# A change to a kernel

A Trainium2 kernel in raw Bass. Each change is traced through the code before it is run; then its result is given, and at the end why.

## The inputs

From the reference program:

~~~python
D_MODEL = 1024
BATCH = 1
SEQ = 256
DEPTH = 2
DEC_BATCH = 8
DEC_SEQ = 1
PAST_LEN = 2048
PAGE_SIZE = 128
RWKV_HEADS = 8
RWKV_HEAD_DIM = 64
RWKV_WIDTH = RWKV_HEADS * RWKV_HEAD_DIM
DECAY_LORA = 64
ICLR_LORA = 64
GATE_LORA = 128
GN_EPS = 64e-5
MLA_HEADS = 8
QK_NOPE_DIM = 64
QK_ROPE_DIM = 32
V_HEAD_DIM = 64
MLA_WIDTH = MLA_HEADS * V_HEAD_DIM
Q_LORA = 256
KV_LORA = 128
ROPE_THETA = 10000.0
MLA_SCALE = (QK_NOPE_DIM + QK_ROPE_DIM) ** -0.5
Q_BLOCK = 128
RWKV_PROJ = 3 * RWKV_WIDTH + DECAY_LORA + ICLR_LORA + GATE_LORA
MLA_PROJ = Q_LORA + KV_LORA + QK_ROPE_DIM
IN_PROJ = RWKV_PROJ + MLA_PROJ
MIX_WIDTH = RWKV_WIDTH + MLA_WIDTH
N_MEM = 256
MEM_HEADS = 4
MEM_HEAD_DIM = D_MODEL // MEM_HEADS
D_FF = 2816
RMS_EPS = 1e-6
kernel_name = 'hymba_rwkv7_mla_macaron_step'
~~~

The reference program's inputs, by name, type and shape:

~~~text
x_prompt: float32 [1, 256, 1024]
x_sample: float32 [8, 1, 1024]
cache_ckv: float32 [2, 160, 128, 128]
cache_krope: float32 [2, 160, 128, 32]
state_wkv: float32 [2, 8, 8, 64, 64]
state_shift: float32 [2, 8, 1792]
cache_mem_k: float32 [2, 8, 256, 4, 256]
cache_mem_v: float32 [2, 8, 256, 4, 256]
page_table: int32 [8, 16]
mem_prompt: float32 [1, 256, 1024]
norm_ffn1: float32 [2, 1024]
ffn1_w_gate: float32 [2, 1024, 2816]
ffn1_w_up: float32 [2, 1024, 2816]
ffn1_w_down: float32 [2, 2816, 1024]
norm_mix: float32 [2, 1024]
w_in: float32 [2, 1024, 2208]
shift_mu: float32 [2, 1792]
rwkv_w0: float32 [2, 512]
rwkv_w_up: float32 [2, 64, 512]
rwkv_a0: float32 [2, 512]
rwkv_a_up: float32 [2, 64, 512]
rwkv_g_up: float32 [2, 128, 512]
rwkv_k_k: float32 [2, 512]
rwkv_k_a: float32 [2, 512]
rwkv_r_k: float32 [2, 8, 64]
rwkv_gn_w: float32 [2, 512]
rwkv_gn_b: float32 [2, 512]
mla_q_norm: float32 [2, 256]
mla_w_uq: float32 [2, 256, 768]
mla_kv_norm: float32 [2, 128]
mla_w_uk: float32 [2, 128, 8, 64]
mla_w_uv: float32 [2, 128, 8, 64]
w_out: float32 [2, 1024, 1024]
norm_cross: float32 [2, 1024]
norm_mem: float32 [2, 1024]
mem_w_q: float32 [2, 1024, 1024]
mem_w_k: float32 [2, 1024, 1024]
mem_w_v: float32 [2, 1024, 1024]
mem_w_o: float32 [2, 1024, 1024]
norm_ffn2: float32 [2, 1024]
ffn2_w_gate: float32 [2, 1024, 2816]
ffn2_w_up: float32 [2, 1024, 2816]
ffn2_w_down: float32 [2, 2816, 1024]
norm_final: float32 [1024]
~~~

## The kernel

This version passes the check below. Parts that the changes do not touch are left out, as marked.

~~~python
from contextlib import ExitStack
import numpy as np
import concourse.bass as bass
from concourse import mybir
ALU = mybir.AluOpType
ACT = mybir.ActivationFunctionType
AX = mybir.AxisListType
F32 = mybir.dt.float32
I32 = mybir.dt.int32
P = 128
DEPTH, D, SEQ, NS = 2, 1024, 256, 8
NT = SEQ + NS
# ... lines 13 to 15 left out
H, HD = 8, 64
NJ = H // 2
# ... lines 18 to 24 left out
CHUNK = 64
LEVELS = 6
MH, MD, NM = 4, 256, 256
MLA_SCALE = (NOPE + ROPE) ** -0.5
MEM_SCALE = MD ** -0.5
RMS_EPS, GN_EPS = 1e-6, 64e-5
# ... lines 31 to 33 left out
for _name, _tiles in (("ffn1", 8), ("mix", 8), ("cross", 8), ("ffn2", 8), ("mem", 8), ("mu", 14), ("w0", 4),
                      ("a0", 4), ("k_k", 4), ("k_a", 4), ("r_k", 4), ("gn_w", 4), ("gn_b", 4), ("q_norm", 2),
                      ("kv_norm", 1)):
    VEC[_name] = (sum(t for _, t in VEC.values()), _tiles)
NV = sum(t for _, t in VEC.values())
# ... lines 39 to 45 stand in the diff
for _name, _cols in (("uq_nope", QT * NJ * P), ("uq_rope", QT * 2 * P), ("uk", NJ * CL), ("uv", H * HD),
                     ("wa_up", H * HD), ("g_up", H * HD)):
    SW[_name] = (sum(t for _, t in SW.values()), _cols)
NSW = sum(t for _, t in SW.values())
# ... lines 50 to 52 left out
SP_PAGES = 16
# ... lines 54 to 59 stand in the diff
        self.name, self.sem, self.unit, self.where = name, sem, unit, where
        self.base, self.per = total
        self.count = {"before": 0, "layer": 0, "after": 0}
    def by(self, instruction, times=1):
        instruction.then_inc(self.sem, self.unit)
        self.count[self.where["phase"]] += times
# ... lines 66 to 68 left out
    def at(self, k):
        phase = self.where["phase"]
        if phase == "before":
            return self.sem, self.unit * k
        if phase == "after":
# ... lines 74 to 93 stand in the diff
    def __init__(self, engine, done):
        self.engine, self.done = engine, done
# ... lines 96 to 102 stand in the diff
        self.tensor, self.at, self.end = tensor, start, end
    def take(self, *dims, parts=P):
        n = int(np.prod(dims))
        assert self.at + n <= self.end, (self.at, n, self.end)
        ap = self.tensor[0:parts, self.at:self.at + n]
        self.at += n
        if len(dims) > 1:
            names = "abcd"[:len(dims)]
            ap = ap.rearrange(f"p ({' '.join(names)}) -> p {' '.join(names)}",
                              **{x: d for x, d in zip(names[1:], dims[1:])})
        return ap
def build(nc, t, totals):
    ctx = ExitStack()
    where = {"phase": "before", "layer": 0}
    signals, milestones = {}, {}
# ... lines 118 to 124 stand in the diff
            signals[name] = Signal(name, ctx.enter_context(nc.semaphore(name)), totals.get(name, (0, 0)), where, unit)
        return signals[name]
    def sbuf(name, shape, dtype=F32):
        return ctx.enter_context(nc.sbuf_tensor(name, shape, dtype))
    with ctx:
        ctx.enter_context(nc.allow_non_contiguous_dma("small strided pieces"))
        bank = [ctx.enter_context(nc.psum_tensor(f"bank{i}", [P, 512], F32)) for i in range(8)]
# ... lines 132 to 144 left out
        small = sbuf("small", [P, NSW])
        spare = sbuf("spare", [P, 1])
        page_table = sbuf("page_table", [1, NS * JS], I32)
        ARENA = 25140
        arena = sbuf("arena", [P, ARENA])
        vec_dram = nc.dram_tensor("sample_vectors", (6, NS, H * HD), F32, kind="Internal").ap()
        out_dram = nc.dram_tensor("sample_outputs", (NS, H * HD), F32, kind="Internal").ap()
        def c(name, *dims):
            at, n = CON[name]
            ap = con[:, at:at + n]
            return ap if not dims else ap.rearrange("p (a b) -> p a b", a=dims[0])
        def v(name, k=0):
            at, _ = VEC[name]
            return vec[:, at + k:at + k + 1]
        def sw(name, **dims):
            at, n = SW[name]
            ap = small[:, at:at + n]
            return ap.rearrange(f"p ({' '.join(dims)}) -> p {' '.join(dims)}", **dims) if dims else ap
        ident = c("ident")
# ... lines 164 to 169 left out
        MIX = r.at
# ... lines 171 to 211 left out
        Bt = r.take(NJ, SEQ)
# ... lines 213 to 216 left out
        tok = [r.take(4, 512) for _ in range(2)]
        MB = [r.take(2, NJ, 2, CHUNK) for _ in range(2)]
        MK = [r.take(2, NJ, 2, CHUNK) for _ in range(2)]
        Ml = [r.take(H, CHUNK) for _ in range(2)]
        X = [r.take(H, CHUNK) for _ in range(2)]
        XT = [r.take(H, CHUNK) for _ in range(2)]
        dcm = [r.take(NJ, P) for _ in range(4)]
        wstat = r.take(NT)
# ... lines 225 to 230 stand in the diff
        r = Region(ring_b[:].rearrange("p u k n -> p (u k n)"), 0, 2 * KF * P)
        logw = r.take(NJ, NT)
        cum = r.take(NJ, SEQ)
        iclr = r.take(NJ, NT)
        kk = r.take(NJ, NT)
        w1 = r.take(NJ, NT)
        svb = r.take(6, HD)
        r = Region(ring_a[:].rearrange("p u g k n -> p (u g k n)"), 0, 4 * KD * P)
        S = r.take(32, HD)
# ... lines 240 to 243 left out
        sv_tok = Region(r.tensor, 0, 3 * NT).take(NJ * P)
        svv = r.take(32)
        skk = r.take(32)
# ... lines 247 to 257 stand in the diff
                return record[b % RECORDS][:, 4 * g:4 * g + 4, :]
            if b % RECORDS == 2:
                home = ring_c[:].rearrange("p s n -> p (s n)") if g < 3 else hT[:].rearrange("p k n -> p (k n)")
            else:
                home = ring_a[:].rearrange("p u g k n -> p (u g k n)") if g < 3 else small[:]
            at = 4 * REC * (g if g < 3 else 0)
            return home[:, at:at + 4 * REC].rearrange("p (j f) -> p j f", j=4)
        def load_page(engine, loaded, layer, b, j, at, times=1):
# ... lines 266 to 281 left out
        oT = mixT[:, 0:NJ, :]
# ... lines 283 to 287 left out
        def mm(out, lhsT, rhs, start=True, stop=True):
            return nc.tensor.matmul(out, lhsT, rhs, start=start, stop=stop)
        def tp(out, in_, n=P):
            return nc.tensor.transpose(out, in_, ident[0:n, 0:n])
        kept = {}
        def wait_apart(engine, *waits):
            for s, value in waits:
                engine.wait_ge(s, value)
            if engine.engine in kept:
                engine.reg_alu(kept[engine.engine], kept[engine.engine], 16 * 3, ALU.bitwise_and)
# ... lines 298 to 304 left out
        def _(sp):
# ... lines 306 to 334 left out
            def blocks(layer):
                for n in range(C_BLOCKS):
                    if n == C_OUT:
                        for b in range(2, NS):
                            sp.wait_ge(*(signal("pv_ready").at(b - 3) if b > 3 else signal("proj_ready").at(18)))
# ... lines 340 to 348 left out
                        sp.wait_ge(*signal("pv_ready").at(7))
# ... lines 350 to 369 left out
        def _(pool):
            chain = Chain(pool, signal("pool_step"))
# ... lines 372 to 375 left out
            with pool.Fori(0, DEPTH) as layer:
# ... lines 377 to 385 left out
                wait_apart(pool, signal("shifted").at(RW))
                stored.by(pool.dma_start(t["o_shift"][layer], shift_out))
                wait_apart(pool, signal("sv_tok_ready").at(1))
# ... lines 389 to 397 left out
                wait_apart(pool, signal("pv_ready").at(NS))
# ... lines 399 to 413 left out
                    chain(nc.gpsimd.tensor_tensor(XT[T], XT[T], mask(c("eye")), ALU.add), signal("xt_begun"))
# ... lines 415 to 426 left out
                wait_apart(pool, signal("z_out").at(4))
                stored.by(pool.dma_start(t["o_wkv"][layer], Z[4].rearrange("p (j v) -> p j v", j=NJ)))
                wait_apart(pool, stored.at(5))
                wait_apart(pool, signal("rwkv_ready").at(4))
# ... lines 431 to 437 stand in the diff
                    signal(f"mem_v_loaded{b}").by(
# ... lines 439 to 450 left out
        def _(pe):
            def sum_squares(into=6, memory=False):
                signal("sumsq_ready").by(mm(bank[into][:, 0:NT], ones[:], mem_squares if memory else squares))
            def keep_warm(times, n=7):
                for _ in range(times):
                    mm(bank[n][:, 0:NT], ones[:], con[:, 0:NT])
# ... lines 457 to 499 left out
            def project(first, tile, n, rhs, ready, width=NT, h=None):
                blk = first + tile // 2
# ... lines 502 to 510 left out
            def gate(n):
# ... lines 512 to 520 left out
            def key_norm(j):
                if j == 0:
                    pe.wait_ge(*signal("kk_squared").at(1))
# ... lines 524 to 528 left out
            def mixing():
# ... lines 530 to 582 left out
                spread = bank[7][:, 0:H * NS].rearrange("p (a g b) -> p a g b", a=2, g=4)
                for g in range(4):
                    last = mm(spread[:, :, g, :], sel[:, g, :], qr[:, :, SEQ:NT])
                signal("qs_ready").by(last)
                attention()
                uv = sw("uv")
                pe.wait_ge(*signal("olat_out").at(len(UNITS)))
                pe.wait_ge(*signal("sample_out").at(1))
                for j in range(NJ):
                    for o0 in (0, 1):
                        h = 2 * j + o0
                        last = mm(bank[j][HD * o0:HD * o0 + HD, 0:NT], uv[:, h * HD:h * HD + HD], olat[:, h, :])
                    signal("omla_ready").by(last)
            def attention():
# ... lines 597 to 606 left out
                def prompt_turn(u):
                    pe.wait_ge(*signal("prob_ready").at(u + 1))
                    if u:
                        pe.wait_ge(*signal("prob_t_out").at(u))
# ... lines 611 to 613 left out
                def prompt_values(u):
                    qt = UNITS[u][0]
                    pe.wait_ge(*signal("prob_t_out").at(u + 1))
                    if u:
                        pe.wait_ge(*signal("olat_out").at(u))
# ... lines 619 to 662 left out
                units = len(UNITS)
                pe.wait_ge(*signal("qs_out").at(1))
                pe.wait_ge(*signal("qlat_out").at(H))
                for m in range(NS + LAG):
# ... lines 667 to 681 left out
                    if b == 6:
                        new = bank[6][0:NS, 0:H * NS]
                        mm(new, ckv[:, SEQ:NT], qlat[:, :, SEQ:NT], True, False)
                        mm(new, kr[:, SEQ:NT], qr_group[:, 0], False, True)
                        signal("snew_ready").by(tp(bank[6][0:NS, 128:128 + CL], ckv[:, SEQ:NT]))
                wait_apart(pe, signal("s_exp_ready").at(NS))
# ... lines 688 to 694 stand in the diff
                pe.wait_ge(*signal("s_picked").at(1))
# ... lines 696 to 703 left out
            def rwkv():
                keep_warm(10)
# ... lines 706 to 736 stand in the diff
                return [(j, o, cc) for j in range(NJ) for o in range(2) for cc in range(2)]
            def rows_of(cc):
                return slice(CHUNK * cc, CHUNK * cc + CHUNK)
            def cols_of(m):
                return slice(CHUNK * m, CHUNK * m + CHUNK)
            def solve():
# ... lines 743 to 774 left out
                wait_apart(pe, signal("at_out").at(2))
# ... lines 776 to 781 stand in the diff
                            wait_apart(pe, signal("tok_out").at(e - 2))
# ... lines 783 to 792 left out
                for n in range(1, LEVELS):
                    for T in range(2):
# ... lines 795 to 797 left out
                        if n == 1:
                            wait_apart(pe, signal("tok_out" if T == 0 else "mk_out").at(1))
# ... lines 800 to 805 left out
                    for T in range(2):
                        k = 2 * (n - 1) + T + 1
                        wait_apart(pe, signal("y_out").at(k))
                        if n == 1:
                            wait_apart(pe, signal("tok_out").at(2))
# ... lines 811 to 820 left out
                        for j, o, cc in each_tile():
                            m = NJ * o + j
                            last = mm(bank[3 * T + 2][rows_of(cc), cols_of(m)], Y[T][rows_of(cc), cols_of(m)],
                                      XT[T][rows_of(cc), m, :])
# ... lines 825 to 831 stand in the diff
                            start=h == 0, stop=True)
                    for j, o, cc in each_tile():
                        m, h = NJ * o + j, 2 * j + o
                        last = mm(bank[3 * T + 1 + cc][rows_of(o), cols_of(j)], tok[T][rows_of(cc), 0, cols_of(h)],
                                  XT[T][rows_of(cc), m, :])
                    signal("wt_ready").by(last)
            def chunks():
                def outputs(n):
                    T, cc = n // 2, n % 2
                    out = bank[3 * T + 1 + cc]
                    if n:
                        for j in range(NJ):
                            add(out[:, cols_of(j)], Z[n][:, j * P:j * P + P], AR[:, j, 1, 64 * n:64 * n + 64], start=j == 0)
                    for j in range(NJ):
                        for o in range(2):
                            h = 2 * j + o
                            add(out[rows_of(o), cols_of(j)], U[T][rows_of(cc), cols_of(h)],
                                MB[T][rows_of(cc), o, j, 1, :], start=n == 0 and j == 0)
# ... lines 850 to 893 stand in the diff
                        pe.wait_ge(*signal("mix_added").at(n - 3))
                        half(n, 0)
                    signal("mix_ready").by(half(n, 1))
            def cross():
# ... lines 898 to 908 left out
                units = [(qt, hp) for hp in range(2) for qt in range(2)]
# ... lines 910 to 965 left out
                pe.wait_ge(*signal("memg_ready").at(1))
# ... lines 967 to 1026 left out
        def _(act):
            chain = Chain(act, signal("act_step"))
            def run(out, in_, func=ACT.Copy, done=None, **more):
                chain(nc.scalar.activation(out, in_, func, **more), signal(done) if done else None)
            def root(ap):
                k = signal("root_ready").count[where["phase"]] + 1
                act.wait_ge(*signal("inverse_ready").at(k))
                run(ap, ap, ACT.Sqrt, "root_ready")
# ... lines 1035 to 1044 left out
            def mixing():
# ... lines 1046 to 1051 left out
                act.wait_ge(*signal("shifted").at(1))
                run(lora[0:64, :], p[0:64, 12, :], ACT.Tanh, "lora_ready")
                run(lora[64:P, :], p[64:P, 12, :], ACT.Copy, "lora_ready")
                for i in range(2 * NJ):
                    act.wait_ge(*signal("wa_ready").at(i + 1))
                    run((iclr if i % 2 else w1)[:, i // 2, :], bank[6 + i % 2][:, 0:NT], done="wa_out")
                    if i == 5:
                        act.wait_ge(*signal("kk_raw").at(1))
                        run(w2.rearrange("p a b -> p (a b)"), kk.rearrange("p a b -> p (a b)"), ACT.Square, "kk_squared")
                for j in range(NJ):
                    run(w1[:, j, :], w1[:, j, :], ACT.Sigmoid, bias=v("w0", j),
                        done="decay_ready" if j == NJ - 1 else None)
# ... lines 1064 to 1069 stand in the diff
                for h in range(H):
                    act.wait_ge(*signal("qlat_ready").at(h + 1))
                    run(qlat[:, h, :], bank[h % 4][:, 0:NT], done="qlat_out")
                def exponentials(u):
# ... lines 1074 to 1076 left out
                    for i in range(nh):
                        row = prob[:, u % 2, i * n:i * n + n]
# ... lines 1079 to 1095 left out
                units = len(UNITS)
                for m in range(NS + LAG):
# ... lines 1098 to 1100 left out
                    if b == NS - 1:
                        act.wait_ge(*signal("sv_turned").at(1))
# ... lines 1103 to 1107 left out
                    if b >= 0:
                        act.wait_ge(*signal("pv_ready").at(b + 1))
# ... lines 1110 to 1112 left out
                    if m == 4:
                        root(w2.rearrange("p a b -> p (a b)"))
                    if m == 5:
                        act.wait_ge(*signal("logw_ready").at(1))
# ... lines 1117 to 1122 stand in the diff
            def rwkv():
                act.wait_ge(*signal("sample_out").at(1))
                act.wait_ge(*signal("stored").at(3))
                for T in range(2):
                    cols = slice(T * P, T * P + P)
# ... lines 1128 to 1152 left out
                for T in range(2):
# ... lines 1154 to 1173 stand in the diff
                root(mem_r)
                def rows(n):
                    return m_rows[:, 2 * n:2 * n + 2, :].rearrange("p b m -> p (b m)")
                def exponentials(u):
                    act.wait_ge(*signal("m_max_ready").at(u + 1))
                    for i in range(2):
                        cols = slice(i * NM, i * NM + NM)
# ... lines 1181 to 1192 left out
                act.wait_ge(*signal("ms_less_max").at(1))
# ... lines 1194 to 1242 left out
        def _(dve):
            chain = Chain(dve, signal("dve_step"))
            def out_of(done):
                return signal(done) if done else None
            def tt(out, a, b, op, done=None):
                chain(nc.vector.tensor_tensor(out, a, b, op), out_of(done))
            def ts(out, a, s1, op0, s2=None, op1=None, done=None):
                if op1 is None:
                    chain(nc.vector.tensor_scalar(out, a, s1, None, op0), out_of(done))
                else:
                    chain(nc.vector.tensor_scalar(out, a, s1, s2, op0, op1), out_of(done))
            def stt(out, a, s, b, op0, op1, done=None):
                chain(nc.vector.scalar_tensor_tensor(out=out, in0=a, scalar=s, in1=b, op0=op0, op1=op1), out_of(done))
            def copy(out, a, done=None):
                chain(nc.vector.tensor_copy(out, a), out_of(done))
# ... lines 1258 to 1267 left out
            def flat(ap):
                return ap.rearrange("p a b -> p (a b)")
            def root_of_inverse(ap):
                k = signal("inverse_ready").count[where["phase"]] + 1
                chain(nc.vector.reciprocal(ap, ap), signal("inverse_ready"))
                dve.wait_ge(*signal("root_ready").at(k))
# ... lines 1274 to 1305 left out
            def mixing():
# ... lines 1307 to 1355 left out
                dve.wait_ge(*signal("ckv_turned").at(1))
# ... lines 1357 to 1362 left out
                dve.wait_ge(*signal("qs_ready").at(1))
# ... lines 1364 to 1389 left out
                def prepare(m):
# ... lines 1391 to 1393 left out
                    if m == 4:
                        dve.wait_ge(*signal("decay_ready").at(1))
                        ts(flat(logw), flat(w1), -DECAY_C, ALU.mult, done="logw_ready")
                        for j in range(NJ):
                            chain(nc.vector.tensor_tensor_scan(cum[:, j, :], c("keep"), logw[:, j, 0:SEQ], 0.0,
                                                               ALU.mult, ALU.add))
                    if m == 5:
                        dve.wait_ge(*signal("iclr_ready").at(1))
                        for j in range(NJ):
                            ts(w1[:, j, :], iclr[:, j, :], -1.0, ALU.add, v("k_a", j), ALU.mult)
                        dve.wait_ge(*signal("root_ready").at(signal("inverse_ready").count["layer"]))
                        tt(flat(kk), flat(kk), flat(w2), ALU.mult)
                        stt(flat(kc), flat(w1), 1.0, flat(kc), ALU.add, ALU.mult)
                    if m == 6:
# ... lines 1408 to 1410 left out
                        dve.wait_ge(*signal("sv_decay").at(1))
                        copy(sv[:, :, 0, :], rr[:, :, SEQ:NT], "sv_ready")
                units = len(UNITS)
                for m in range(NS + LAG):
# ... lines 1415 to 1421 left out
                    if b >= 0:
                        dve.wait_ge(*signal("pt_ready").at(b + 1))
                        if b >= 2:
                            dve.wait_ge(*signal("pv_ready").at(b - 1))
# ... lines 1426 to 1431 left out
                    if b == 6:
                        dve.wait_ge(*signal("snew_ready").at(1))
# ... lines 1434 to 1440 left out
                dve.wait_ge(*signal("stats_turned").at(1))
# ... lines 1442 to 1445 left out
                dve.wait_ge(*signal("s_shares").at(1))
# ... lines 1447 to 1451 left out
                tt(s_fresh, over(s_best, NS, NS, H), last_dim(ident[0:NS, 0:NS], NS, NS, H), ALU.mult)
                dve.wait_ge(*signal("weights_turned").at(1))
                tt(s_pick, over(c("pick"), P, NS, H), last_dim(bank[2][:, 2 * P:2 * P + NS], P, NS, H), ALU.mult,
# ... lines 1455 to 1460 stand in the diff
                def by_key(n):
# ... lines 1462 to 1482 left out
            def rwkv():
                dve.wait_ge(*signal("omla_out").at(NJ))
                dve.wait_ge(*signal("stored").at(3))
                for T in range(2):
                    cols = slice(T * P, T * P + P)
                    tt(dex[:, :, cols], cum[:, :, cols], logw[:, :, cols], ALU.subtract, "decays")
                for T in range(2):
                    cols = slice(T * P, T * P + P)
                    dve.wait_ge(*signal("decays_ready").at(T + 1))
# ... lines 1492 to 1497 stand in the diff
                        tt(MB[T][:, o].rearrange("p j a t -> p j (a t)"),
                           bank[4 * T + o][:, 0:512].rearrange("p (j n) -> p j n", j=NJ),
                           over(c("mb"), P, NJ, 2 * CHUNK), ALU.mult, "mb_out" if o else None)
# ... lines 1501 to 1508 left out
                for T in range(2):
                    cols = slice(T * P, T * P + P)
# ... lines 1511 to 1519 left out
                for n in range(1, LEVELS):
                    for T in range(2):
                        k = 2 * (n - 1) + T + 1
                        if n < LEVELS - 1:
                            dve.wait_ge(*signal("x_ready").at(k))
                            tt(flat(X[T]), flat(X[T]), bank[3 * T + 1][:, 0:512], ALU.subtract, "x_out")
                        dve.wait_ge(*signal("xt_ready").at(k))
                        tt(flat(XT[T]), flat(XT[T]), bank[3 * T + 2][:, 0:512], ALU.subtract, "xt_out")
                    for i in range(2 * n - 2, min(2 * n, 9)):
                        step_samples(i)
# ... lines 1530 to 1535 stand in the diff
                    if n:
                        dve.wait_ge(*signal("u_ready").at(n))
# ... lines 1538 to 1570 stand in the diff
                    dve.wait_ge(*signal("mix_ready").at(n + 1))
                    tt(xT[:, n, :], xT[:, n, :], bank[4 + n % 4][:, 0:NT], ALU.add, "mix_added")
                    ts(hx[:, n, :], xT[:, n, :], v("cross", n), ALU.mult, done="h_ready")
                    add_square(xT[:, n, :], squares, n % 2)
            def cross():
# ... lines 1576 to 1617 left out
                dve.wait_ge(*signal("ms_exp_ready").at(1))
# ... lines 1619 to 1652 left out
            where["phase"] = "after"
            stats(1, rstd[:])
# ... lines 1655 to 1661 stand in the diff
        at, n = CON[name]
        con[:, at:at + n] = a.reshape(P, n)
    i = np.arange(P)
    row, col = i[:, None], i[None, :]
# ... lines 1666 to 1684 left out
    put("lvl", np.stack(lvl, 1))
# ... lines 1686 to 1691 stand in the diff
    from concourse.bass_utils import run_bass_kernel_spmd
    a = {k: np.asarray(v) for k, v in inputs.items()}
    L = DEPTH
    def cols(w, n):
# ... lines 1696 to 1737 left out
    totals = {}
    for _ in range(2):
# ... lines 1740 to 1743 left out
        totals = build(nc, t, totals)
# ... lines 1745 to 1756 left out
    return tuple(np.ascontiguousarray(o) for o in out)
~~~

## The check

Each version is built for the chip and then run in the instruction-level simulator with its race detector on. The run must end, and the outputs must be finite and agree with the reference within bounds. A version can fail by a data race, a semaphore race, a deadlock, NaN or inf, wrong values, a read of memory that it has not written, or a refusal by the build. The simulator fills memory that was never written with NaN and refuses most reads of bytes that still belong to an earlier tile.

## Change 1, to the kernel above

~~~diff
--- before.py
+++ after.py
@@ -39,7 +39,7 @@
 CON = {}
 for _name, _cols in (("ident", P), ("blk", P), ("rot", P), ("sel", 4 * P), ("cos", NT), ("sin", NT),
                      ("causal", P), ("pick", H), ("mk", 2 * CHUNK), ("mb", 2 * CHUNK), ("lvl", LEVELS * CHUNK), ("neg0", CHUNK), ("eye", CHUNK),
-                     ("keep", SEQ)):
+                     ("keep", SEQ), ("cen", P), ("sum8", NJ * H), ("bc8", NJ * P)):
     CON[_name] = (sum(t for _, t in CON.values()), _cols)
 NC_ = sum(t for _, t in CON.values())
 SW = {}
@@ -54,6 +54,7 @@
 RECORDS = 4
 LAG = 0
 MIXED = [12, 13, 4, 5, 6, 7, 0, 1, 2, 3, 8, 9, 10, 11]
+EARLY = 3 * CHUNK
 UNITS = [(0, 0, 4), (0, 4, 4)] + [(1, h, 2) for h in range(0, H, 2)]
 class Signal:
     def __init__(self, name, sem, total, where, unit):
@@ -74,20 +75,21 @@
             return self.sem, self.unit * (self.base + DEPTH * self.per + k)
         return self.sem, self.where["layer"] * (self.unit * self.per) + (k + self.base) * self.unit
 class Milestone:
-    def __init__(self, shared, place):
-        self.shared, self.place = shared, place
+    def __init__(self, shared, places):
+        self.shared, self.known, self.places = shared, places, []
     def by(self, instruction):
         self.shared.by(instruction)
-        self.place = self.shared.count["layer"]
+        self.places.append(self.shared.count["layer"])
     def at(self, k):
-        return self.shared.at(self.place)
+        places = self.places if len(self.places) >= k else self.known
+        return self.shared.at(places[k - 1] if places else 1)
 MILESTONES = {
-    "tensor_milestones": "ckv_turned qs_ready snew_ready stats_turned weights_turned sv_turned so_turned gn_mean bonus_ready gn_var "
-                         "gate_up",
+    "tensor_milestones": "ckv_turned qs_ready snew_ready stats_turned weights_turned sv_turned so_turned gate_up gn_centred gn_variance gn_spread "
+                         "bonus_ready",
     "vector_milestones": "cq_ready ckv_ready kr_ready qs_out s_gaps s_weights s_picked kk_raw logw_ready sv_ready state_ready so_ready so_out "
-                         "rkr_ready centred bonus_out memg_ready ms_less_max "
+                         "rkr_ready gn_scaled gn_inverse bonus_out memg_ready ms_less_max "
                          "ms_prob_ready",
-    "scalar_milestones": "kk_squared decay_ready iclr_ready sv_decay sv_tok_ready s_shares gd_ready gn_squared gate_out ms_exp_ready",
+    "scalar_milestones": "kk_squared decay_ready iclr_ready sv_decay sv_tok_ready s_shares gd_ready gate_out gn_squared gn_rooted ms_exp_ready",
 }
 MILESTONE_OF = {name: shared for shared, names in MILESTONES.items() for name in names.split()}
 class Chain:
@@ -96,7 +98,7 @@
     def __call__(self, instruction, signal=None):
         signal = signal or self.done
         signal.by(instruction)
-        events = 1 if isinstance(signal, Milestone) else signal.count[signal.where["phase"]]
+        events = len(signal.places) if isinstance(signal, Milestone) else signal.count[signal.where["phase"]]
         self.engine.wait_ge(*signal.at(events))
 class Region:
     def __init__(self, tensor, start, end):
@@ -118,7 +120,7 @@
     def signal(name):
         if name in MILESTONE_OF:
             if name not in milestones:
-                milestones[name] = Milestone(signal(MILESTONE_OF[name]), totals.get(name, 1))
+                milestones[name] = Milestone(signal(MILESTONE_OF[name]), totals.get(name, []))
             return milestones[name]
         if name not in signals:
             unit = 16 if "loaded" in name or "spread" in name or name == "stored" else 1
@@ -225,6 +227,8 @@
         Y = [dinv.rearrange("p j t -> p (j t)")[:, 512 * T:512 * T + 512] for T in range(2)]
         U = [Kt.rearrange("p j t -> p (j t)")[:, 512 * T:512 * T + 512] for T in range(2)]
         G = [dex.rearrange("p j t -> p (j t)")[:, 512 * T:512 * T + 512] for T in range(2)]
+        squared = Bt.rearrange("p j t -> p (j t)")
+        Zd = G[0]
         WT = [Ml[n // 2].rearrange("p m t -> p (m t)")[:, 256 * (n % 2):256 * (n % 2) + 256] for n in range(4)]
         Z = [None] + [a.rearrange("p m t -> p (m t)") for a in X]
         Z += [dinv.rearrange("p j t -> p (j t)")[:, 512 * T:512 * T + 512] for T in range(2)]
@@ -247,11 +251,8 @@
         so = r.take(32)
         lora = Region(r.tensor, r.at, r.end).take(NT)
         so_tok = r.take(NJ * P)
-        r = Region(arena, MIX, ARENA)
-        gate = r.take(NJ, NT)
-        bonus = r.take(NJ, NT)
-        e1 = r.take(NJ, NT)
-        e2 = r.take(NJ, NT)
+        gate, bonus = w1, small[:, 0:NJ * NT].rearrange("p (j t) -> p j t", j=NJ)
+        r8 = wstat[0:H, :]
         mixT = hT
         def pages(b, g):
             if b % RECORDS < 2:
@@ -431,7 +432,7 @@
                 for b in range(4, NS):
                     signal(f"mem_k_loaded{b}").by(
                         pool.dma_start(mem_slot(b), t["mem_k"][layer, b].rearrange("p a b -> p (a b)")))
-                wait_apart(pool, signal("rwkv_mixed").at(NJ))
+                wait_apart(pool, signal("rwkv_mixed").at(2))
                 signal("mem_loaded").by(pool.dma_start(memg, t["mem"]))
                 for b in range(NS):
                     wait_apart(pool, signal("mem_k_used").at(b + 1))
@@ -688,7 +689,12 @@
                 pe.wait_ge(*signal("pt_out").at(NS))
                 tp(bank[2][0:NS, 0:P], s_bias)
                 signal("stats_turned").by(tp(bank[2][0:NS, P:2 * P], s_sum))
-                keep_warm(4, 6)
+                pe.wait_ge(*signal("prob_t_out").at(units))
+                pe.wait_ge(*signal("olat_out").at(units))
+                pe.wait_ge(*signal("gd_ready").at(1))
+                for j in range(NJ):
+                    last = mm(bank[2 * j + 1 if j < 3 else 6][:, 0:NT], sw("g_up")[:, j * P:j * P + P], p[:, 13, :])
+                signal("gate_up").by(last)
                 wait_apart(pe, signal("s_weights").at(1))
                 signal("weights_turned").by(
                     tp(bank[2][:, 2 * P:2 * P + NS], s_wide.rearrange("p g r h -> p (g r h)"), NS))
@@ -706,31 +712,6 @@
                 pe.wait_ge(*signal("omla_out").at(NJ))
                 solve()
                 chunks()
-                keep_warm(2)
-                wait_apart(pe, signal("so_loaded").at(1))
-                wait_apart(pe, signal("rwkv_out").at(4))
-                for j in range(NJ):
-                    last = tp(bank[5][:, j * NS:j * NS + NS], so_tok[0:NS, j * P:j * P + P], NS)
-                signal("so_turned").by(last)
-                pe.wait_ge(*signal("so_out").at(1))
-                pe.wait_ge(*signal("z_out").at(4))
-                for j in range(NJ):
-                    last = mm(bank[j][:, 0:NT], c("blk"), oT[:, j, :])
-                signal("gn_mean").by(last)
-                pe.wait_ge(*signal("rkr_ready").at(1))
-                for j in range(NJ):
-                    last = mm(bank[4 + j][:, 0:NT], c("blk"), e1[:, j, :])
-                signal("bonus_ready").by(last)
-                pe.wait_ge(*signal("gn_squared").at(1))
-                pe.wait_ge(*signal("centred").at(1))
-                for j in range(NJ):
-                    last = mm(bank[j][:, 0:NT], c("blk"), e2[:, j, :])
-                signal("gn_var").by(last)
-                pe.wait_ge(*signal("bonus_out").at(1))
-                pe.wait_ge(*signal("gd_ready").at(1))
-                for j in range(NJ):
-                    last = mm(bank[4 + j][:, 0:NT], sw("g_up")[:, j * P:j * P + P], wstat)
-                signal("gate_up").by(last)
             def add(out, lhsT, rhs, start=False, stop=False):
                 return nc.tensor.matmul(out, lhsT, rhs, start=start, stop=stop, skip_group_check=True)
             def each_tile():
@@ -776,6 +757,14 @@
                 turn(1, 0, 6)
                 turn(1, 3, 7)
                 def between(n):
+                    if n >= 4:
+                        wait_apart(pe, signal("rkr_ready").at(1))
+                        for i in range(2):
+                            if n == 5:
+                                wait_apart(pe, signal("bonus_out").at(i + 1))
+                            else:
+                                wait_apart(pe, signal("tok_out").at(9 + i))
+                            signal("bonus_ready").by(mm(bank[6 + i][:, 0:NT], c("blk"), bonus[:, 2 * (n - 4) + i, :]))
                     for i in range(2):
                         e = 2 * n + 3 + i
                         if n < 4:
@@ -825,7 +814,6 @@
                         signal("xt_ready").by(last)
                 for T in range(2):
                     wait_apart(pe, signal("xt_out").at(2 * (LEVELS - 2) + T + 1))
-                    wait_apart(pe, signal("tok_out").at(9 + T))
                     for j, o, cc in each_tile():
                         m, h = NJ * o + j, 2 * j + o
                         add(bank[3 * T][rows_of(cc), cols_of(h)], XT[T][rows_of(cc), m, :], G[T][rows_of(cc), cols_of(h)],
@@ -850,44 +838,94 @@
                             last = add(out[rows_of(o), cols_of(j)], tok[T][rows_of(cc), 3, cols_of(h)],
                                        MK[T][rows_of(cc), o, j, 1, :], stop=True)
                     signal("rwkv_ready").by(last)
+                def columns(late):
+                    return slice(EARLY, NT) if late else slice(0, EARLY)
+                def centred(late):
+                    n = columns(late)
+                    width = n.stop - n.start
+                    for j in range(NJ):
+                        b, at = (3, j * width) if late else (j // 2, j % 2 * width)
+                        last = mm(bank[b][:, at:at + width], c("cen"), oT[:, j, n])
+                    signal("gn_centred").by(last)
+                def variance(late):
+                    n = columns(late)
+                    width = n.stop - n.start
+                    wait_apart(pe, signal("gn_squared").at(2 if late else 1))
+                    sums = c("sum8", NJ)
+                    for j in range(NJ):
+                        last = mm(bank[0 if late else 2][0:H, 0:width], sums[:, j, :],
+                                  squared[:, j * width:j * width + width], j == 0, j == NJ - 1)
+                    signal("gn_variance").by(last)
+                def spread(late):
+                    n = columns(late)
+                    width = n.stop - n.start
+                    wait_apart(pe, signal("gn_rooted").at(2 if late else 1))
+                    back = c("bc8", NJ)
+                    for j in range(NJ):
+                        b, at = (1, j * width) if late else ((2, 7)[j // 2], j % 2 * width)
+                        last = mm(bank[b][:, at:at + width], back[0:H, j, :], r8[:, n])
+                    signal("gn_spread").by(last)
+                def new_keys(n):
+                    T, cc = n // 2, n % 2
+                    for j in range(NJ):
+                        js = slice(j * P, j * P + P)
+                        add(bank[6][:, js], tok[T][rows_of(cc), 2, js], tok[T][rows_of(cc), 3, js], start=j == 0)
+                def state(n):
+                    T, cc = n // 2, n % 2
+                    for j in range(NJ):
+                        js = slice(j * P, j * P + P)
+                        last = add(bank[6][:, js], tok[T][rows_of(cc), 1, js], U[T][rows_of(cc), js], stop=True)
+                    signal("z_ready").by(last)
                 for n in range(4):
                     T, cc = n // 2, n % 2
-                    z = bank[6]
                     if n:
-                        keep_warm(2)
                         wait_apart(pe, signal("z_out").at(n))
                         wait_apart(pe, signal("wt_out").at(T + 1))
                         for j in range(NJ):
                             last = add(bank[3 * T][rows_of(cc), j * P:j * P + P], WT[n][:, cols_of(j)],
                                        Z[n][:, j * P:j * P + P], stop=True)
                         signal("u_ready").by(last)
-                    for j in range(NJ):
-                        js = slice(j * P, j * P + P)
-                        add(z[:, js], tok[T][rows_of(cc), 2, js], tok[T][rows_of(cc), 3, js], start=j == 0)
-                    if n:
-                        for j in range(NJ):
-                            js = slice(j * P, j * P + P)
-                            add(z[:, js], ident, Z[n][:, js])
-                        outputs(n - 1)
-                    wait_apart(pe, signal("u_out").at(n + 1))
-                    for j in range(NJ):
-                        js = slice(j * P, j * P + P)
-                        last = add(z[:, js], tok[T][rows_of(cc), 1, js], U[T][rows_of(cc), js], stop=True)
-                    signal("z_ready").by(last)
-                    if n == 0:
-                        wait_apart(pe, signal("wt_out").at(2))
+                    else:
+                        wait_apart(pe, signal("bonus_out").at(4))
+                    if n < 3:
+                        new_keys(n)
+                        wait_apart(pe, signal("u_out").at(n + 1))
+                        state(n)
+                        if n == 0:
+                            wait_apart(pe, signal("wt_out").at(2))
+                        outputs(n)
+                wait_apart(pe, signal("rwkv_out").at(3))
+                centred(False)
+                wait_apart(pe, signal("so_loaded").at(1))
+                for j in range(NJ):
+                    last = tp(bank[7][:, j * NS:j * NS + NS], so_tok[0:NS, j * P:j * P + P], NS)
+                signal("so_turned").by(last)
+                wait_apart(pe, signal("u_out").at(4))
                 outputs(3)
+                variance(False)
+                wait_apart(pe, signal("rwkv_out").at(4))
+                wait_apart(pe, signal("so_out").at(1))
+                centred(True)
+                new_keys(3)
+                wait_apart(pe, signal("gn_scaled").at(1))
+                variance(True)
+                state(3)
+                spread(False)
+                spread(True)
             def mix_out():
                 def half(n, half):
                     w = block_of(C_OUT + n // 2).rearrange("p (u k n) -> p u k n", u=2, k=KD)
                     for j in range(NJ):
                         k = j if half else NJ + j
-                        if half:
-                            pe.wait_ge(*signal("rwkv_mixed").at(j + 1))
+                        if half and j == 0:
+                            pe.wait_ge(*signal("rwkv_mixed").at(2))
                         last = mm(bank[4 + n % 4][:, 0:NT], w[:, n % 2, k, :], mixT[:, k, :], k == NJ, k == NJ - 1)
                     return last
-                pe.wait_ge(*signal("gate_out").at(1))
                 for n in range(4):
+                    if n == 2:
+                        pe.wait_ge(*signal("z_out").at(4))
+                    if n == 3:
+                        pe.wait_ge(*signal("rwkv_mixed").at(1))
                     half(n, 0)
                 for n in range(KD):
                     if n >= 4:
@@ -1064,6 +1102,8 @@
                 for j in range(NJ):
                     run(iclr[:, j, :], iclr[:, j, :], ACT.Sigmoid, bias=v("a0", j),
                         done="iclr_ready" if j == NJ - 1 else None)
+                act.wait_ge(*signal("shifted").at(2))
+                run(p[:, 13, :], p[:, 13, :], ACT.Sigmoid, done="gd_ready")
                 for j in range(NJ + 2):
                     act.wait_ge(*signal("q_ready").at(j + 1))
                     run(qn[:, j, :] if j < NJ else qr_raw[:, j - NJ, :], bank[j][:, 0:NT], done="q_out")
@@ -1117,6 +1157,9 @@
                         run(sv[:, :, 1, :], logw[:, :, SEQ:NT], ACT.Exp, "sv_decay")
                 act.wait_ge(*signal("s_gaps").at(1))
                 run(s_share.rearrange("p a h -> p (a h)"), s_share.rearrange("p a h -> p (a h)"), ACT.Exp, "s_shares")
+                act.wait_ge(*signal("gate_up").at(1))
+                for j in range(NJ):
+                    run(gate[:, j, :], bank[2 * j + 1 if j < 3 else 6][:, 0:NT], done="gate_out" if j == NJ - 1 else None)
                 for j in range(NJ):
                     act.wait_ge(*signal("omla_ready").at(j + 1))
                     run(mixT[:, NJ + j, :], bank[j][:, 0:NT], done="omla_out")
@@ -1154,20 +1197,23 @@
                     act.wait_ge(*signal("wt_ready").at(T + 1))
                     for cc in range(2):
                         run(WT[2 * T + cc], bank[3 * T + 1 + cc][:, 0:256], done="wt_out" if cc else None)
+                run(spare[:, 0:1], spare[:, 0:1], ACT.Sqrt)
                 for n in range(4):
                     act.wait_ge(*signal("rwkv_ready").at(n + 1))
                     run(oT[:, :, 64 * n:64 * n + 64], bank[3 * (n // 2) + 1 + n % 2][:, 0:256].rearrange("p (j t) -> p j t", j=NJ),
                         done="rwkv_out")
-                act.wait_ge(*signal("z_out").at(4))
-                run(wstat, p[:, 13, :], ACT.Sigmoid, "gd_ready")
-                act.wait_ge(*signal("centred").at(1))
-                act.wait_ge(*signal("bonus_ready").at(1))
-                run(e2.rearrange("p a b -> p (a b)"), oT_flat, ACT.Square, "gn_squared")
-                act.wait_ge(*signal("gate_up").at(1))
-                for j in range(NJ):
-                    run(gate[:, j, :], bank[4 + j][:, 0:NT], done="gate_out" if j == NJ - 1 else None)
-                run(spare[:], spare[:], ACT.Sqrt)
-                root(e2.rearrange("p a b -> p (a b)"))
+                    if n == 2:
+                        act.wait_ge(*signal("gn_centred").at(1))
+                        for i in range(2):
+                            run(squared[:, 2 * EARLY * i:2 * EARLY * i + 2 * EARLY], bank[i][:, 0:2 * EARLY], ACT.Square,
+                                "gn_squared" if i else None)
+                late = NJ * (NT - EARLY)
+                act.wait_ge(*signal("gn_centred").at(2))
+                act.wait_ge(*signal("gn_variance").at(1))
+                run(squared[:, 0:late], bank[3][:, 0:late], ACT.Square, "gn_squared")
+                for n, cols in enumerate((slice(0, EARLY), slice(EARLY, NT))):
+                    act.wait_ge(*signal("gn_inverse").at(n + 1))
+                    run(r8[:, cols], r8[:, cols], ACT.Sqrt, "gn_rooted")
             oT_flat = oT.rearrange("p a b -> p (a b)")
             def cross():
                 root_of_norm()
@@ -1455,6 +1501,10 @@
                    "s_picked")
                 dve.wait_ge(*signal("s_mixed").at(1))
                 copy(olat[:, :, SEQ:NT], bank[0][:, 0:NS * H].rearrange("p (b h) -> p h b", b=NS), "sample_out")
+                dve.wait_ge(*signal("pv_ready").at(NS))
+                tt(flat(bonus), flat(rr), flat(kc), ALU.mult)
+                for j in range(NJ):
+                    ts(bonus[:, j, :], bonus[:, j, :], v("r_k", j), ALU.mult, done="rkr_ready" if j == NJ - 1 else None)
             rr, kc, vv = p[:, 0:NJ, :], p[:, NJ:2 * NJ, :], p[:, 2 * NJ:3 * NJ, :]
             def step_samples(s):
                 full = [P, 32, HD]
@@ -1492,6 +1542,32 @@
                     tt(AR[:, :, 0, cols], kk[:, :, cols], dex[:, :, cols], ALU.mult)
                     tt(AR[:, :, 1, cols], rr[:, :, cols], din[:, :, cols], ALU.mult)
                     tt(Bt[:, :, cols], iclr[:, :, cols], dinv[:, :, cols], ALU.mult, "operands_ready")
+                def group_norm():
+                    early, late = slice(0, EARLY), slice(EARLY, NT)
+                    dve.wait_ge(*signal("so_turned").at(1))
+                    copy(oT[:, :, SEQ:NT], bank[7][:, 0:NJ * NS].rearrange("p (a b) -> p a b", a=NJ), "so_out")
+                    for i in range(2):
+                        js = slice(2 * i, 2 * i + 2)
+                        dve.wait_ge(*signal("gn_squared").at(1))
+                        tt(oT[:, js, early], bank[i][:, 0:2 * EARLY].rearrange("p (j t) -> p j t", j=2), gate[:, js, early],
+                           ALU.mult, "gn_scaled" if i else None)
+                    dve.wait_ge(*signal("gn_variance").at(1))
+                    ts(r8[:, early], bank[2][0:H, 0:EARLY], 1.0 / HD, ALU.mult, GN_EPS, ALU.add)
+                    chain(nc.vector.reciprocal(r8[:, early], r8[:, early]), signal("gn_inverse"))
+                    dve.wait_ge(*signal("gn_squared").at(2))
+                    tt(oT[:, :, late], bank[3][:, 0:NJ * (NT - EARLY)].rearrange("p (j t) -> p j t", j=NJ), gate[:, :, late],
+                       ALU.mult)
+                    dve.wait_ge(*signal("gn_variance").at(2))
+                    ts(r8[:, late], bank[0][0:H, 0:NT - EARLY], 1.0 / HD, ALU.mult, GN_EPS, ALU.add)
+                    chain(nc.vector.reciprocal(r8[:, late], r8[:, late]), signal("gn_inverse"))
+                def bonuses(n):
+                    if n == 4:
+                        dve.wait_ge(*signal("gate_out").at(1))
+                    for j in range(2 * (n - 4), 2 * (n - 4) + 2):
+                        dve.wait_ge(*signal("bonus_ready").at(j + 1))
+                        tt(bonus[:, j, :], bank[6 + j % 2][:, 0:NT], vv[:, j, :], ALU.mult, "bonus_out")
+                        stt(bonus[:, j, :], bonus[:, j, :], v("gn_b", j), gate[:, j, :], ALU.add, ALU.mult)
+                        ts(gate[:, j, :], gate[:, j, :], v("gn_w", j), ALU.mult)
                 def masked(T):
                     dve.wait_ge(*signal("mb_ready").at(T + 1))
                     for o in range(2):
@@ -1530,6 +1606,8 @@
                     if n < 5:
                         at = CHUNK * n - 1
                         tt(dcm[n - 1], over(c("blk"), P, NJ, P), din[:, :, at:at + 1].broadcast_to([P, NJ, P]), ALU.mult)
+                    if n >= 4:
+                        bonuses(n)
                 for n in range(4):
                     T, cc = n // 2, n % 2
                     rows = slice(CHUNK * cc, CHUNK * cc + CHUNK)
@@ -1538,33 +1616,27 @@
                     else:
                         dve.wait_ge(*signal("wt_ready").at(1))
                     copy(U[T][rows, :], bank[3 * T][rows, 0:512], "u_out")
+                    if n:
+                        tt(Zd, Z[n], flat(dcm[n]), ALU.mult)
+                    if n == 3:
+                        group_norm()
                     dve.wait_ge(*signal("z_ready").at(n + 1))
                     if n == 0:
                         dve.wait_ge(*signal("tok_turned").at(10))
-                    tt(Z[n + 1], bank[6][:, 0:512], flat(dcm[n]), ALU.mult, "z_out")
-                dve.wait_ge(*signal("so_turned").at(1))
-                copy(oT[:, :, SEQ:NT], bank[5][:, 0:NJ * NS].rearrange("p (a b) -> p a b", a=NJ), "so_out")
-                dve.wait_ge(*signal("rwkv_out").at(4))
-                tt(flat(e1), flat(rr), flat(kc), ALU.mult)
-                for j in range(NJ):
-                    ts(e1[:, j, :], e1[:, j, :], v("r_k", j), ALU.mult, done="rkr_ready" if j == NJ - 1 else None)
-                dve.wait_ge(*signal("gn_mean").at(1))
-                for j in range(NJ):
-                    stt(oT[:, j, :], bank[j][:, 0:NT], -1.0 / HD, oT[:, j, :], ALU.mult, ALU.add,
-                        "centred" if j == NJ - 1 else None)
-                dve.wait_ge(*signal("bonus_ready").at(1))
-                for j in range(NJ):
-                    tt(bonus[:, j, :], bank[4 + j][:, 0:NT], vv[:, j, :], ALU.mult,
-                       "bonus_out" if j == NJ - 1 else None)
-                dve.wait_ge(*signal("gn_var").at(1))
-                for j in range(NJ):
-                    ts(e2[:, j, :], bank[j][:, 0:NT], 1.0 / HD, ALU.mult, GN_EPS, ALU.add)
-                root_of_inverse(flat(e2))
-                dve.wait_ge(*signal("gate_out").at(1))
-                for j in range(NJ):
-                    stt(oT[:, j, :], oT[:, j, :], v("gn_w", j), e2[:, j, :], ALU.mult, ALU.mult)
-                    stt(oT[:, j, :], oT[:, j, :], v("gn_b", j), bonus[:, j, :], ALU.add, ALU.add)
-                    tt(oT[:, j, :], oT[:, j, :], gate[:, j, :], ALU.mult, "rwkv_mixed")
+                    tt(Z[n + 1], bank[6][:, 0:512], flat(dcm[n]), ALU.mult, None if n else "z_out")
+                    if n:
+                        tt(Z[n + 1], Z[n + 1], Zd, ALU.add, "z_out")
+                early, late = slice(0, EARLY), slice(EARLY, NT)
+                for i in range(2):
+                    js = slice(2 * i, 2 * i + 2)
+                    dve.wait_ge(*signal("gn_spread").at(1))
+                    tt(oT[:, js, early], oT[:, js, early],
+                       bank[(2, 7)[i]][:, 0:2 * EARLY].rearrange("p (j t) -> p j t", j=2), ALU.mult)
+                tt(oT[:, :, early], oT[:, :, early], bonus[:, :, early], ALU.add, "rwkv_mixed")
+                dve.wait_ge(*signal("gn_spread").at(2))
+                tt(oT[:, :, late], oT[:, :, late],
+                   bank[1][:, 0:NJ * (NT - EARLY)].rearrange("p (j t) -> p j t", j=NJ), ALU.mult)
+                tt(oT[:, :, late], oT[:, :, late], bonus[:, :, late], ALU.add, "rwkv_mixed")
                 clear(squares)
                 dve.wait_ge(*signal("stored").at(5))
                 for n in range(KD):
@@ -1655,7 +1727,7 @@
             for k in range(KD):
                 tt(hT[:, k, :], hT[:, k, :], rstd[:], ALU.mult, "final_ready" if k == KD - 1 else None)
     return ({name: (s.count["before"], s.count["layer"]) for name, s in signals.items()}
-            | {name: m.place for name, m in milestones.items()})
+            | {name: m.places for name, m in milestones.items()})
 def lay_out_constants():
     con = np.zeros((P, NC_), np.float32)
     def put(name, a):
@@ -1686,6 +1758,13 @@
     put("neg0", level(u, s, 0) * -1.0)
     put("eye", (s == u).astype(np.float32))
     put("keep", np.broadcast_to(np.arange(SEQ) % CHUNK != 0, (P, SEQ)).astype(np.float32))
+    put("cen", np.eye(P) - (row // HD == col // HD) / HD)
+    head = np.arange(H)
+    owner = 2 * np.arange(NJ)[:, None] + i[None, :] // HD
+    put("sum8", (owner.T[:, :, None] == head).astype(np.float32))
+    back = np.zeros((P, NJ, P), np.float32)
+    back[:H] = owner[None] == head[:, None, None]
+    put("bc8", back)
     return con
 def kernel(**inputs):
     import concourse.bacc as bacc
~~~

### Trace

1. Hunks in order.
- `CON` gains `cen` (128), `sum8` (4*8=32), `bc8` (4*128=512): 672 columns, 2688 bytes per partition.
- `EARLY` = 192. `Milestone` keeps a list of places, and `Chain` uses its length.
- Milestone names: `gn_mean`, `gn_var` and `centred` go; `gn_centred`, `gn_variance`, `gn_spread`, `gn_scaled`, `gn_inverse` and `gn_rooted` come.
- Buffers: `squared` = Bt, `Zd` = G[0], `gate` = w1, `bonus` = small[0:1056], `r8` = wstat[0:8].
- Pool waits `rwkv_mixed` 2 instead of 4.
- PE attention: gate matmuls go into banks 1, 3, 5, 6 and signal `gate_up`. The old norm tail is removed. `between` adds bonus sums in banks 6 and 7. `chunks` is reordered with the norm woven in. `mix_out` gets new waits.
- ACT: sigmoid of p[:,13] early, gate copies after `s_shares`, squares and roots moved.
- DVE: bonus product early, `bonuses`, `group_norm`, `Zd`, and a two-part `rwkv_mixed`.
- The host fills the new constants.

2. Milestones. Pass one uses place 1; pass two uses the recorded list. `places[k - 1]` for `gn_squared` 2 is its second place. `bonus_ready` and `bonus_out` have four entries, and `signal("bonus_out").at(4)` finds the fourth. Names and lists match.

3. Constants. `sums[:, j, :]` is [128, 8] and `squared` is the moving operand, giving [8, width]. `back[0:H, j, :]` is [8, 128] against `r8` [8, width]. `cen` is symmetric, so `lhsT` needs no transpose. Early widths are 2*192 = 384 columns and late ones 4*72 = 288, both under 512. The SBUF total cannot be formed.

4. `gd_ready`. ACT waits `shifted` 2. `MIXED` starts 12, 13, so the second shifted tile is 13, which is what the sigmoid reads in place. PE waits `gd_ready` before reading p[:,13]. Ordered.

5. Gate matmuls, before side. PE waits `pt_out` 8, `prob_t_out` units and `olat_out` units, then writes `bank[2 * j + 1 if j < 3 else 6]`, that is 1, 3, 5, 6. DVE's last read of w1 is in `prepare(5)`, ahead of its work for sample 7, so ACT's write of `gate` into w1 is behind it through `pt_out` 8. Who last read banks 1, 3 and 5 lies partly in left-out lines.

6. Gate matmuls, after side. ACT does `act.wait_ge(*signal("gate_up").at(1))`, then reads bank 1 (j=0), bank 3 (j=1), bank 5 and bank 6, with `gate_out` only on the last. Who next writes bank 1? After attention PE runs `mm(bank[j][HD * o0:HD * o0 + HD, 0:NT], uv..., olat...)` for j = 0..3, so banks 0, 1, 2, 3. Its waits are `olat_out` units, already met before `gate_up`, and `sample_out` 1. Does `sample_out` carry ACT's progress? DVE gives it after `s_mixed`, from PE. PE gave that after `s_picked`, from DVE, whose chain uses ACT's `s_shares`. ACT issues `s_shares` before it waits for `gate_up`. So this chain holds no gate copy.

7. Can a left-out line close it? The printed ACT code runs `s_shares`, the gate copies, then `omla_out`. The only ACT events after a gate copy are its own `act_step` count, `gate_out` and `omla_out`. The left-out lines are unchanged. In the earlier version `gate_out` came after `chunks`, so a wait for it inside attention would have hung. PE waits for `omla_out` only after the write in question. The printed waits on `gate_out` are now only DVE's in `bonuses(4)`, later; the old `pe.wait_ge(*signal("gate_out").at(1))` in `mix_out` is removed and was later too. PE's write of bank 1 (omla j=1) and bank 3 (j=3) is therefore unordered with ACT's reads of the gate there. By time ACT is likely ahead: four copies against several PE/DVE round trips. Likelihood is no ordering, though. The Trainium skill's PSUM page says a TensorE write and a ScalarE read of one bank and quadrant at once collide, and asks for semaphore guarding by bank.

8. Banks 5 and 6 of the gate. The next printed PE use is in `rwkv`, after `omla_out` 4, which follows the copies on ACT with chained waits. Closed for those two.

9. Bonus. DVE writes small[0:1056] after `pv_ready` 8, so the pages kept in `small` are spent; it covers uq_nope and 32 columns of uq_rope, both used earlier. When `small` and ring_b (which holds w1) are reloaded is in left-out lines. In `between(4)` PE waits `rkr_ready` and `tok_out` 9, 10; at n=5 it waits `bonus_out` 1, 2, which DVE gives in its n=4 trip. `bonuses(5)` follows the `xt_out` 9 and 10 that PE needs. No cycle.

10. `chunks`, n=0: PE waits `bonus_out` 4 before bank 6 is reused. At n=1, `Zd` overwrites G[0] after `u_ready` 1, which follows PE's read of G[0]. At n=3: `u_out` 4, then `group_norm` waits `so_turned`, which PE issues before waiting `u_out` 4. The early centring goes to banks 0 and 1 after `rwkv_out` 3; ACT squares them, and DVE scales after `gn_squared` 1. Late centring in bank 3 follows `u_out` 4. `variance(True)` takes bank 0 after `gn_scaled`. `spread` takes banks 2, 7, 1 after the roots. ACT overwrites `squared` after `gn_variance` 1. No circular wait on printed lines; the place of Pool's `so_loaded` is not printed.

11. `mix_out`: bank 4 is free by `rwkv_out` 3, bank 5 by `rwkv_out` 4, bank 6 waits `z_out` 4, bank 7 waits `rwkv_mixed` 1, which follows the early spread reads. Closed.

12. Weighing. Values look right and no deadlock shows. The open fault is step 7: ACT's gate reads in banks 1 and 3 against PE's omla writes, with nothing between. It holds on every schedule as a missing order and is met in the first layer. The forecast is a data race on PSUM; the remaining doubt is whether the detector reports a pair that the timing keeps apart.

Verdict before the run: it fails with a data race (chance of passing: 27 in 100).

### Result

The version failed with a data race.

~~~text
PsumBankConflict: PSUM bank conflict (core 0): PE WRITE(bank1) and the earlier Activation READ(bank1) both use PSUM bank 1, partitions 0-31, and nothing orders them: the earlier instruction is Activation instruction #115 and engine PE is only synchronized with Activation instructions through #114.
Prior Instruction I-5371 : ACT Activation wait:S[tensor_milestones]>=R[Activation_tmp_5368] out=[dt.float32@ring_b_set+4192:[[5632, 128], [1, 264]]] in=[dt.float32@bank1_set:[[512, 128], [1, 264]], 0, 1, 0] func=ActivationFunctionType.Copy  update:S[act_step]++1
Current Instruction I-2959 :  PE Matmult out=[dt.float32@bank1_set:[[512, 64], [1, 264]]] in=[dt.float32@arena_set+12944:[[25140, 128], [1, 264]], dt.float32@small_set+2176:[[3584, 128], [1, 64]]] start_tensor_calc=True stop_tensor_calc=True tile_size=(128, 64) tile_position=(0, 0) 
~~~

## Trying a fix

Step 7 found it. Activation #115 (I-5371) is the first gate copy, reading bank 1 into `w1` in ring_b; PE's I-2959 is the `uv` matmul for j = 1. PE knows ACT only through #114. A `gate_out` wait before that loop covers banks 1 and 3.

~~~diff
--- before.py
+++ after.py
@@ -590,4 +590,5 @@
                 pe.wait_ge(*signal("olat_out").at(len(UNITS)))
                 pe.wait_ge(*signal("sample_out").at(1))
+                pe.wait_ge(*signal("gate_out").at(1))
                 for j in range(NJ):
                     for o0 in (0, 1):
~~~

`gate_out` ends the fourth chained copy, so every gate read precedes the `omla` writes. ACT needs only `s_gaps` and `gate_up` first, and PE has issued `gate_up` already, so no cycle forms. No count or space changes. The risk is a hidden second fault: likely a reload of `small` or ring_b in left-out lines while `bonus` or `gate` is still read, or a later order in `chunks`. The printed orders there appear closed. Chance of passing: 74 in 100.

The patched version passed the check.

The pass confirms that the missing order was the fault and that no second one shows in the check; nothing was run on a chip. The patch cures it: PE now waits past the last gate copy. It also holds back the j = 0 product in bank 0, which needs no gate copy and could go first, with the wait at j = 1. The forecast's reload risk rested on left-out lines, and the run shows no fault there.

## Why change 1 failed

The Trainium skill's PSUM page gives the rule: a TensorE write and a ScalarE read of one bank and quadrant must be ordered by semaphore. Before the change the gate product came after `chunks`, in banks 4 to 7, and `mix_out` waited for `gate_out` before PE wrote them again. On a chip an overlap raises a collision error and can spoil the read or overwrite gate values. Whether the timing brings the two together is not run.

The trace in hindsight. The forecast was right, and by the real cause. Steps 6 and 7 decided it: they follow `sample_out` back to `s_shares`, find no gate copy on the path, and name both banks. The result settles the doubt in step 12: the detector reports the pair from the missing order alone. The pass of the patched version supports the closings in steps 8 to 11 as far as the check goes, and the check finds no fault in the reload of `small` and `ring_b` or in the place of `so_loaded`, which those steps left open because the lines are left out. Step 5 had left the earlier readers of banks 1, 3 and 5 open for the same reason, and the check finds no fault there either. Step 2 says too much in "Pass one uses place 1": `at` uses a place already recorded in that pass, and falls back to 1 only for one not yet recorded; nothing in the verdict turns on it.

To carry over. When a matmul and its ACT copies move to an earlier phase, check each PSUM bank they use against the other engines' accesses before and after. For the next PE writer, confirm that one of its waits reaches past the last ACT copy that reads that bank, rather than only past an earlier instruction on ACT.
